# A change to a kernel

A Trainium2 kernel in raw Bass. Each change is traced through the code before it is run; then its result is given, and at the end why.

## The inputs

From the reference program:

~~~python
D_MODEL = 1024
BATCH = 1
SEQ = 512
DEPTH = 1
DEC_BATCH = 1
DEC_SEQ = 512
PAST_LEN = 128
MIX_WIDTH = D_MODEL
MLA_WIDTH = MIX_WIDTH // 2
POOL_WIDTH = MIX_WIDTH - MLA_WIDTH
N_HEADS = 8
QK_NOPE_DIM = 64
QK_ROPE_DIM = 32
QK_HEAD_DIM = QK_NOPE_DIM + QK_ROPE_DIM
V_HEAD_DIM = MLA_WIDTH // N_HEADS
Q_LORA_RANK = D_MODEL // 4
KV_LORA_RANK = D_MODEL // 8
ROPE_THETA = 10000.0
Q_BLOCK = 128
POOL_WINDOWS = (2, 4, 8, 16)
N_POOL_GROUPS = len(POOL_WINDOWS)
POOL_GROUP_DIM = POOL_WIDTH // N_POOL_GROUPS
IN_WIDTH = Q_LORA_RANK + KV_LORA_RANK + QK_ROPE_DIM + POOL_WIDTH
D_FF = 2816
CONV_WIDTH = 3
PLE_DIM = 256
EPS = 1e-6
kernel_name = 'hybrid_mla_pool_encoder'
_drawn_inputs = setup_inputs
def setup_inputs(seed: int = 0) -> dict:
    key = jax.random.key(seed)
    ks = jax.random.split(key, 24)
    f32 = jnp.float32
    def nrm(k, shape, fan_in):
        return jax.random.normal(k, shape, f32) * (fan_in ** -0.5)
    def gain(k, shape):
        return 1.0 + 0.05 * jax.random.normal(k, shape, f32)
    L = DEPTH
    return {
        'x_prompt': jax.random.normal(ks[0], (BATCH, SEQ, D_MODEL), f32),
        'x_sample': jax.random.normal(ks[1], (DEC_BATCH, DEC_SEQ, D_MODEL), f32),
        'p_prompt': jax.random.normal(ks[2], (DEPTH, BATCH, SEQ, PLE_DIM), f32),
        'p_sample': jax.random.normal(ks[3], (DEPTH, DEC_BATCH, DEC_SEQ, PLE_DIM), f32),
        'norm1': gain(ks[4], (L, D_MODEL)),
        'w_in': nrm(ks[5], (L, D_MODEL, IN_WIDTH), D_MODEL),
        'q_a_norm': gain(ks[6], (L, Q_LORA_RANK)),
        'w_q_b': nrm(ks[7], (L, Q_LORA_RANK, N_HEADS, QK_HEAD_DIM), Q_LORA_RANK),
        'kv_a_norm': gain(ks[8], (L, KV_LORA_RANK)),
        'w_kv_b': nrm(ks[9], (L, KV_LORA_RANK, N_HEADS, QK_NOPE_DIM + V_HEAD_DIM), KV_LORA_RANK),
        'pool_w': nrm(ks[10], (L, N_POOL_GROUPS, POOL_GROUP_DIM, POOL_GROUP_DIM), POOL_GROUP_DIM),
        'pool_scale': gain(ks[11], (L, POOL_WIDTH)),
        'w_out': nrm(ks[12], (L, MIX_WIDTH, D_MODEL), MIX_WIDTH),
        'norm2': gain(ks[13], (L, D_MODEL)),
        'w_up': nrm(ks[14], (L, D_MODEL, 2 * D_FF), D_MODEL),
        'conv_w': nrm(ks[15], (L, CONV_WIDTH, 2 * D_FF), CONV_WIDTH),
        'conv_b': 0.02 * jax.random.normal(ks[16], (L, 2 * D_FF), f32),
        'w_down': nrm(ks[17], (L, D_FF, D_MODEL), D_FF),
        'norm3': gain(ks[18], (L, D_MODEL)),
        'w_ple_gate': nrm(ks[19], (L, D_MODEL, D_MODEL), D_MODEL),
        'b_ple_gate': 0.02 * jax.random.normal(ks[20], (L, D_MODEL), f32),
        'w_ple_proj': nrm(ks[21], (L, PLE_DIM, D_MODEL), PLE_DIM),
        'final_norm': gain(ks[22], (D_MODEL,)),
    }
def setup_inputs(seed=0):
    import zlib
    import numpy as np
    out = dict(_drawn_inputs(seed))
    spreads = {}
    factors = {'q_a_norm': 8.0,
     'kv_a_norm': 8.0,
     'conv_b': 18.047,
     'norm3': 200.0,
     'b_ple_gate': 200.0,
     'pool_scale': 8.0,
     'norm2': 6.879,
     'p_prompt': 2.794,
     'p_sample': 2.796,
     'w_ple_gate': 3.976,
     'w_ple_proj': 2.785}
    for name, (base, spread) in spreads.items():
        noise = np.random.default_rng([zlib.crc32(name.encode()), seed]).standard_normal(out[name].shape)
        drawn = base * np.exp(spread * noise) if base else spread * noise
        out[name] = __import__('jax').numpy.asarray(drawn.astype(out[name].dtype))
    for name, factor in factors.items():
        out[name] = (out[name] * factor).astype(out[name].dtype)
    return out
~~~

## The kernel

This version passes the check below. Parts that the changes do not touch are left out, as marked.

~~~python
from contextlib import ExitStack
import numpy as np
import concourse.bass as bass
from concourse import mybir
F32 = mybir.dt.float32
F32R = mybir.dt.float32r
ACT = mybir.ActivationFunctionType
ALU = mybir.AluOpType
AX_X = mybir.AxisListType.X
P = 128
D = 1024
S = 512
NSEQ = 2
KT = D // P
TT = S // P
Q_RANK, KV_RANK, ROPE, NOPE, V_DIM, HEADS = 256, 128, 32, 64, 64, 8
HEAD = NOPE + ROPE
POOL_WINDOWS = (2, 4, 8, 16)
PAD = 8
UB = S + 2 * PAD
FF = 2816
FT = FF // P
NPAIR = FT // 2
EPS = 1e-6
LINE = 16
N1 = 4 * 2 * FT
N2, N3, GQ = N1 + KT, N1 + 2 * KT, N1 + 3 * KT
GKV, PSC, BG = GQ + 2, GQ + 3, GQ + 7
NPAR = BG + KT
T_IN, T_POOL, T_ATT, T_OUT = 0, 6, 9, 17
POOL_TILE = {3: 2, 2: 3, 1: 4, 0: 7}
MIX_BANK = (6, 7, 4, 5, 6, 7, 6, 7)
T_UP = T_OUT + NSEQ * KT
T_DN = T_UP
NU = 7 * NPAIR
T_GATE = T_DN + NU
DN_G = (0, None, 2, None, None, 1, None)
DN_S = (None, 1, None, 2, 0, None, 3)
DN_W = ((0, 0), None, (1, 0), None, None, None, (1, 1))
DN_T = (None, 3, None, 1, 0, 2, None)
DN_FRESH = (0, 1, 4)
DN_ADD = ((1, 4), (1, 0), (0, 4), (0, 4), (0, 0), (1, 4))
X3 = tuple((s, b + m) for s, b in ((1, 0), (0, 4), (0, 0), (1, 4)) for m in range(4))
X3_AT = {v: j for j, v in enumerate(X3)}
# ... lines 45 to 50 stand in the diff
UP_SLOT = {"1": 0, "6": 1, "5": 2, "2": 3, "7": 0, "3": 1, "4": 2}
UP_COUNT = {"2": 1, "1": 2, "6": 3, "5": 4, "7": 5, "3": 6, "4": 7}
ENTRY = ("1", "5", "6", "2", "7", "3", "4")
PIECE = {"1": 0, "2": 4, "b": 8, "3": 12, "5": 16, "6": 20, "7": 24, "4": 28}
WHOLE_DONE = (1, 2, 4, 8)
def encoder(nc, x, p_in, w, y, consts):
    with ExitStack() as ctx:
        def sb(name, shape, dt=F32):
            return ctx.enter_context(nc.sbuf_tensor(name, shape, dt))
        def sem(name):
            return ctx.enter_context(nc.semaphore(name))
        par = sb("par", [P, LINE * -(-NPAR // LINE)])
        XT = sb("XT", [P, NSEQ * KT * S])
        XH = sb("XH", [P, NSEQ, KT, S], F32R)
        XL = sb("XL", [P, NSEQ, KT, S], F32R)
        XS = (1, 0)
        xt = XT[:, :].rearrange("p (s k t) -> p s k t", s=NSEQ, k=KT)
        R = sb("R", [P, NSEQ, S])
        ident = sb("ident", [P, P])
        ones = sb("ones", [P, P])
        WR = sb("WR", [P, 2, KT, P])
        WH = sb("WH", [P, 2, KT, P], F32R)
        WL = sb("WL", [P, 2, KT, P], F32R)
        diag = sb("diag", [P, TT, P])
        edge = sb("edge", [P, 4, 2 * PAD])
        V_COL, R_COL, SSX, NB, FS, FV, FR, HALF, CP = 0, 40, 80, 88, 100, 116, 124, 132, 140
        RS, RC = FS, FV
        col = sb("col", [P, LINE * -(-(CP + 32) // LINE)])
        SF = sb("SF", [P, LINE * -(-5124 // LINE)])
        with ExitStack() as tail:
            TL = tail.enter_context(nc.sbuf_tensor("TL", [P, 14 * D], F32))
        GHL = sb("GHL", [P, 2, 2, NSEQ, S], F32R)
        WDHL = sb("WDHL", [P, 2, 2, D], F32R)
        CHL = sb("CHL", [P, 2, 3, NSEQ, S], F32R)
        RB = sb("RB", [P, S])
        xtok = [v.rearrange("p (a d) -> p a d", a=TT) for v in (SF[:, 0:TT * D], TL[:, 0:TT * D])]
        prow = XT[:, 4096 - 512:4096].rearrange("p (a d) -> p a d", a=4)
        SQ = SF[:, 0:1024].rearrange("p (s t) -> p s t", s=NSEQ)
        SQT = SF[:, 1024:1536]
        ub = SF[:, 1540:1540 + 2 * UB].rearrange("p (s t) -> p s t", s=NSEQ)
# ... lines 91 to 93 left out
        PD = XT[:, 0:4096].rearrange("p (s g t) -> p s g t", s=NSEQ, g=4)
        cs = XT[:, 4096:7168].rearrange("p (c s t) -> p c s t", c=3, s=NSEQ)
# ... lines 96 to 98 left out
        QF = R
# ... lines 100 to 108 left out
        SG = SF[:, 0:2048].rearrange("p (f s t) -> p f s t", f=2, s=NSEQ)
        CV = SF[:, 2048:3072].rearrange("p (s t) -> p s t", s=NSEQ)
# ... lines 111 to 115 left out
        def s1_buf(f):
            return (RB[:, :], R[:, 1, :])[f].rearrange("p (k m) -> p k m", k=4)
        S2 = R[:, 0, :].rearrange("p (k m) -> p k m", k=4)
# ... lines 119 to 143 left out
        ptok = TL[:, 8 * D:10 * D].rearrange("p (s t d) -> p s t d", s=NSEQ, t=TT)
# ... lines 145 to 149 left out
        PH, PL = (CHL[:, :, :, :, :].rearrange("p a c s t -> p (a c s t)")[:, b * D:(b + 2) * D].rearrange("p (k s t) -> p k s t", k=2, s=NSEQ)
# ... lines 151 to 154 left out
        xt_dram = nc.dram_tensor("xt_scratch", (P, NSEQ * KT * S), F32, kind="Internal").ap()
# ... lines 156 to 162 left out
        x_in, wd_in, g_in = lane_in, lane_in[:4], lane_in[4:]
# ... lines 164 to 175 left out
        x_tr, x_hi, x_split, x_sq = sem("x_tr"), sem("x_hi"), sem("x_split"), sem("x_sq")
# ... lines 177 to 182 left out
        chain, diff_ready = ([sem(f"{n}{s}") for s in range(NSEQ)] for n in ("window_steps", "diff_ready"))
# ... lines 184 to 214 left out
        def unit_done(n):
            p, k = divmod(n, NPAIR)
# ... lines 217 to 258 left out
        def windows(eng, g, s, steps, fused):
# ... lines 260 to 266 left out
            for k in range(g + 1):
                left, right = (1, 0) if k == 0 else (1 << (k - 1), 1 << (k - 1))
                lo, hi = lo + left, hi - right
                if g == 0:
                    done(eng.tensor_tensor(mean_u, u[:, PAD - 1:PAD + S - 1], u[:, PAD:PAD + S], ALU.add))
# ... lines 272 to 274 left out
                done(eng.tensor_tensor(nxt[:, lo:hi], cur[:, lo - left:hi - left], cur[:, lo + right:hi + right], ALU.add))
# ... lines 276 to 278 left out
            e0, e1 = (col[:, CP + 2 * PAD * s + PAD * e:CP + 2 * PAD * s + PAD * (e + 1)] for e in range(2))
            done(eng.tensor_tensor(e0, mid[:, 0:PAD], edge[:, g, 0:PAD], ALU.mult))
            done(eng.tensor_tensor(e1, mid[:, S - PAD:S], edge[:, g, PAD:2 * PAD], ALU.mult))
            eng.wait_ge(chain[s], steps)
            if fused:
                done(eng.scalar_tensor_tensor(mean_u, mid, 1.0 / POOL_WINDOWS[g], u[:, PAD:PAD + S],
                                              ALU.mult, ALU.subtract))
            else:
                done(eng.tensor_scalar(mean_u, mid, 1.0 / POOL_WINDOWS[g], 1.0, ALU.mult, ALU.mult))
                eng.wait_ge(chain[s], steps)
                done(eng.tensor_tensor(mean_u, mean_u, u[:, PAD:PAD + S], ALU.subtract))
            eng.wait_ge(chain[s], steps)
            eng.tensor_tensor(PD[:, s, g, 0:PAD], e0, u[:, PAD:2 * PAD], ALU.subtract)
            eng.tensor_tensor(PD[:, s, g, S - PAD:S], e1, u[:, S:S + PAD], ALU.subtract).then_inc(diff_ready[s], 1)
            eng.wait_ge(diff_ready[s], 4 - g)
            return steps
        def wtile(v):
            return v.rearrange("(k p) m -> p k m", p=P)
        @block.sync
        def _(sp):
            sp.dma_start(ident[:, :], consts["ident"]).then_inc(ident_in, 16)
            cols_in = [320, 256, 416 + 3 * P, 416 + 2 * P, 416 + P, 0, None, 128, 416]
            def load_x(s, q):
                cols = slice(q * 2 * P, (q + 1) * 2 * P)
                sp.dma_start(xtok[s][:, :, cols], x[s].rearrange("(t p) d -> p t d", p=P)[:, :, cols]).then_inc(x_in[s * TT + q], 16)
            def first_in(n):
                sp.dma_start(WR[:, n, :, :], wtile(w["w_in"][:, cols_in[n]:cols_in[n] + P])).then_inc(win_in[n], 16)
            load_x(0, 0)
            load_x(0, 1)
            first_in(0)
            load_x(0, 2)
            load_x(0, 3)
            load_x(1, 0)
            load_x(1, 1)
            first_in(1)
            load_x(1, 2)
            load_x(1, 3)
            def load_in(n):
# ... lines 317 to 323 stand in the diff
            sp.wait_ge(x_split, 2 * KT)
            load_in(3)
            for h in (1, 0):
                sp.dma_start(xt_dram[:, h * 4096:(h + 1) * 4096], XT[:, h * 4096:(h + 1) * 4096]).then_inc(xt_spilled[h], 16)
            for n in range(4, T_POOL):
                load_in(n)
            sp.wait_ge(w_lo, T_POOL - 1)
            sp.dma_start(WR[:, slot(T_POOL), 5:8, :], w["pool_w"][1:4].rearrange("g c d -> c g d")).then_inc(poolw_in, 16)
            for n in range(T_POOL + 1, T_ATT):
                load_in(n)
            sp.wait_ge(w_lo, T_ATT - 1)
            sp.dma_start(WR[:, slot(T_ATT), 4:5, :], w["pool_w"][0:1].rearrange("g c d -> c g d")).then_inc(poolw_in, 16)
            for k in range(2):
                sp.dma_start(WR[:, slot(T_ATT), 2 * k:2 * k + 2, 0:HEAD], w["w_q_b"][k * P:(k + 1) * P, 0:2, :]).then_inc(wq_in, 16)
            sp.dma_start(WR[:, slot(T_ATT), 5:7, :], w["w_kv_b"][:, 0:2, :]).then_inc(wkv_in, 16)
            with sp.Fori(1, HEADS // 2) as i:
                sp.wait_ge(w_lo, i * 2 + (T_ATT - 1))
                for k in range(2):
                    sp.dma_start(WR[:, slot(T_ATT), 2 * k:2 * k + 2, 0:HEAD],
                                 w["w_q_b"][k * P:(k + 1) * P, bass.ds(i * 2, 2), :]).then_inc(wq_in, 16)
                sp.wait_ge(w_lo, i * 2 + T_ATT)
                sp.dma_start(WR[:, slot(T_ATT + 1), 0:2, :], w["w_kv_b"][:, bass.ds(i * 2, 2), :]).then_inc(wkv_in, 16)
            def load_out(n):
                m = (n - T_OUT) % KT
                sp.wait_ge(w_lo, n - 1)
                sp.dma_start(WR[:, slot(n), :, :], wtile(w["w_out"][:, m * P:(m + 1) * P])).then_inc(ring_in[slot(n)], 16)
            def load_raw(i, f, r):
                cols = bass.ds(i * 2 * P + (f * P + (r // 2) * FF), P)
                sp.dma_start(quarter(f, r), w["w_up"][4 * P * (r % 2):4 * P * (r % 2 + 1), cols].rearrange("(k p) m -> p k m", p=P)).then_inc(raw_in[f][r % 2], 16)
            def load_first(r):
                sp.dma_start(RAWE[:, r // 2, 4 * (r % 2):4 * (r % 2) + 4, :], w["w_up"][4 * P * (r % 2):4 * P * (r % 2 + 1), (r // 2) * FF:(r // 2) * FF + P].rearrange(
                    "(k p) m -> p k m", p=P)).then_inc(raw_in[0][r % 2], 16)
            def store_x2(piece, s, a, b):
                cols = slice((XS[s] * KT + a) * S, (XS[s] * KT + b) * S)
# ... lines 358 to 446 left out
            def load_down(n):
                p, k = divmod(n, NPAIR)
# ... lines 449 to 456 left out
            def load_g(n):
                p, k = divmod(n, NPAIR)
# ... lines 459 to 511 left out
            for k in range(NSEQ * KT):
# ... lines 513 to 517 left out
                if k == NSEQ * KT - 3:
                    store(0)
            store(1)
            for a in range(3):
                sp.wait_ge(out_done[a], 16 * ((NSEQ * TT + 2 - a) // 3))
        @block.tensor
        def _(pe):
            def x_unit(u):
                s, f = divmod(u, KT)
                pe.wait_ge(x_in[s * TT + f // 2], 16)
                if u >= 5:
                    pe.wait_ge(x_split, u - 4)
                b = x_bank(u)
                for t in range(TT):
                    ins = pe.transpose(b[:, t * P:(t + 1) * P], xtok[s][:, t, f * P:(f + 1) * P], ident[:, :])
                ins.then_inc(x_tr, 1)
            def in_tile(a, s, kts=range(KT), fresh=False):
                n = a + (a >= T_POOL)
                for k in kts:
                    if fresh:
                        pe.wait_ge(x_split, s * KT + k + 1)
                    ins = mm3(pe, ps[2 * (a % 2) + s][:, :], WH[:, slot(n), k, :], WL[:, slot(n), k, :],
                              XH[:, s, k, :], XL[:, s, k, :], k == 0, k == KT - 1)
                    if k == KT - 1:
                        ins.then_inc(acc_ready, 1)
# ... lines 543 to 570 left out
            pe.wait_ge(par_copied, 1)
            pe.transpose(ps[7][:, 0:88], prow[0:88, 0, :], ident[0:88, 0:88])
            pe.transpose(ps[7][:, 88:176], prow[0:88, 1, :], ident[0:88, 0:88])
            pe.wait_ge(gains_in, 16 * 6)
            rest = NPAR - N2
            pe.transpose(ps[7][:, 256:256 + rest], prow[0:rest, 2, :], ident[0:rest, 0:rest]).then_inc(par_tr, 1)
            pe.wait_ge(w_lo, 1)
            for k in range(KT):
                in_tile(0, 0, [k], fresh=True)
                x_unit(5 + k)
            for k in range(KT):
                in_tile(0, 1, [k], fresh=True)
                if k < 3:
                    x_unit(KT + 5 + k)
            for a in range(1, 8):
                if a == 6:
                    for q in range(4):
                        mix(q)
                pe.wait_ge(w_lo, a + (a >= T_POOL) + 1)
                for s in range(NSEQ):
                    if a >= 2:
                        pe.wait_ge(acc_free, 2 * (a - 2) + s + 1)
                    if a == 7:
                        if s == 0:
                            in_tile(a, s, range(4))
                            pe.wait_ge(sq_ready, 4)
                            pe.wait_ge(v_ready, 3)
                            sums(6, 1).then_inc(ss_ready, 1)
                            in_tile(a, s, range(4, KT))
                            pe.wait_ge(mix_hi, 3)
                            spread(B_Q, 4)
                        else:
                            in_tile(a, s, range(6))
                            pe.wait_ge(mix_hi, 4)
# ... lines 605 to 613 stand in the diff
                        spread(B_KV + 1, 5)
                    if a == 6 and s == 0:
                        mix(4)
                        mix(5)
                if a == 2:
                    pe.wait_ge(sq_ready, 2)
                    for s in range(NSEQ):
                        ins = sums(6, s)
                    ins.then_inc(ss_ready, 1)
                if a == 3:
                    pe.wait_ge(r_copied, 2)
                    spread(B_KV, 4)
                if a == 6:
                    pe.wait_ge(mix_hi, 5)
                    pe.wait_ge(sq_ready, 3)
                    sums(6, 0).then_inc(ss_ready, 1)
            def project_q(i, j, free, count):
                s, h = divmod(j, 2)
                if j == 0:
                    pe.wait_ge(w_lo, i * 2 + (T_ATT + 1))
                pe.wait_ge(free, count)
                for k in range(2):
                    ins = mm3(pe, ps[0][:, :], WH[:, slot(T_ATT), 2 * k + h, :], WL[:, slot(T_ATT), 2 * k + h, :],
                              CHL[:, 0, k, s, :], CHL[:, 1, k, s, :], k == 0, k == 1)
                ins.then_inc(q_proj, 1)
            def project_k(i, s, free, count):
                if s == 0:
                    pe.wait_ge(w_lo, i * 2 + (T_ATT + 2))
                pe.wait_ge(free, count)
                bank = 0 if i else (1, 6)[s]
                a, b = kv_place(i)
                ins = mm3(pe, ps[bank][:, :], WH[:, a, b, :], WL[:, a, b, :],
                          CHL[:, 0, 2, s, :], CHL[:, 1, 2, s, :], True, True)
                ins.then_inc(k_proj, 1)
# ... lines 648 to 663 left out
            def scores(i, u):
                j, t = divmod(u, TT)
                s, h = divmod(j, 2)
# ... lines 667 to 820 left out
            def whole(c, ks=range(KT)):
                s, val = divmod(c, 2)
# ... lines 823 to 842 left out
                for kind in STEADY:
                    pe.wait_ge(uw_lo, i * 14 + (base + UP_COUNT[kind]))
                    if kind == "1":
                        pe.wait_ge(conv_done, i * 8 + (before + 1))
                    if kind == "6":
                        pe.wait_ge(conv_done, i * 8 + (before + 4))
                    if kind == "5":
                        pe.wait_ge(conv_done, i * 8 + (before + 3))
                    if kind == "2":
                        pe.wait_ge(m_copied, copy_at(0, i, f, True))
                    if kind == "7":
                        pe.wait_ge(m_summed, sum_at(1, i, f, True))
                    if kind == "4":
                        pe.wait_ge(m_summed, sum_at(2, i, f, True))
                    product(kind, f, UP_SLOT[kind])
            def down(n):
                p, k = divmod(n, NPAIR)
                pe.wait_ge(w_lo, T_DN + n + 1)
                pe.wait_ge(g_lo, n + 1)
                wh, wl = up_w(WH, d_slot(n)), up_w(WL, d_slot(n))
                for m in range(4):
                    if k == 0:
                        if p < 2:
                            pe.wait_ge(conv_done, 4 * FT - 4 * (1 - p))
                        elif p == 2:
                            pe.wait_ge(m_copied, 4 * NPAIR + m + 1)
                        else:
                            pe.wait_ge(dn_free, 4 * (p - 3) + m + 1)
                    ins = mm3(pe, ps[4 * (p % 2) + m][:, :], wh[:, m, :], wl[:, m, :], GH[:, n % 4, :], GL[:, n % 4, :],
                              k == 0 and p in DN_FRESH, k == NPAIR - 1, skip=True)
                    if k == NPAIR - 1:
                        ins.then_inc(dn_ready, 1)
                if k < NPAIR - 1:
# ... lines 876 to 882 stand in the diff
            ins.then_inc(ss_ready, 1)
            whole(0, range(2, KT))
            spread(B_X2 + 1, 5)
            whole(1)
            entry("1")
            whole(2)
            whole(3)
            for kind in ENTRY[1:]:
                entry(kind)
            with pe.Fori(1, NPAIR) as i:
                up(i, 0)
                up(i, 1)
            for n in range(NU - 2):
                down(n)
            pe.wait_ge(sq_sum, 15 + 12)
            sums(6, 0).then_inc(ss_ready, 1)
            for n in range(NU - 2, NU):
                down(n)
            spread(B_X3, 7)
            def gate(k):
                s, m = divmod(k, KT)
                n, c = T_GATE + k, k % 2
                pe.wait_ge(w_lo, n + 1)
                if k >= 2:
                    pe.wait_ge(gz_ready, k - 1)
                else:
                    pe.wait_ge(dn_free, 16 + c + 1)
                for a in range(KT):
                    if m == 0:
                        pe.wait_ge(b_lo, 32 + X3_AT[s, a] + 1)
                    ins = mm3(pe, ps[4 + c][:, :], WH[:, slot(n), a, :], WL[:, slot(n), a, :],
                              XH[:, s, a, :], XL[:, s, a, :], a == 0, a == KT - 1)
                ins.then_inc(gate_ready, 1)
# ... lines 916 to 937 left out
            pe.wait_ge(v_ready, 7)
            pe.wait_ge(sq_sum, 15 + 2 * KT)
            pe.wait_ge(dn_free, 24)
            sums(2, 1).then_inc(ss_ready, 1)
            gate(KT)
            pe.wait_ge(r_copied, 3)
            spread(B_X3 + 1, 3)
            gate(KT + 1)
            pe.wait_ge(r_copied, 4)
            pe.wait_ge(x4_ready, KT)
            turn_x4(0, [0, 1])
            gate(KT + 2)
            gate(KT + 3)
            turn_x4(0, [2, 3])
            for k in range(KT + 4, 2 * KT):
                gate(k)
            pe.wait_ge(x4_ready, 2 * KT)
            turn_x4(1)
        @block.scalar
        def _(act):
            act.dma_start(prow[0:KT, 3, :], w["norm1"].rearrange("(k p) -> k p", p=P)).then_inc(norm1_in, 16)
            small = [("norm2", 8), ("norm3", 8), ("q_a_norm", 2), ("kv_a_norm", 1), ("pool_scale", 4),
                     ("b_ple_gate", 8)]
            r = 0
            for name, k in small:
                act.dma_start(prow[r:r + k, 2, :], w[name].rearrange("(k p) -> k p", p=P)).then_inc(gains_in, 16)
                r += k
            taps = [w["conv_w"][k] for k in range(3)] + [w["conv_b"]]
            for k in range(4):
                h = (k % 2) * 44
                act.dma_start(prow[h:h + 44, k // 2, :], taps[k].rearrange("(k p) -> k p", p=P)).then_inc(taps_in, 16)
            def x_unit(u):
                s, f = divmod(u, KT)
                act.wait_ge(x_tr, u + 1)
# ... lines 972 to 982 stand in the diff
            act.activation(SF[:, 4096:4097], ones[:, 0:1], ACT.Copy)
            act.wait_ge(par_copied, 1)
            for u in range(3):
                x_unit(u)
            act.wait_ge(win_in[0], 16)
            act.wait_ge(rot_done, 2)
            split_w_hi(act, 0, None, 0)
            for u in range(3, 2 * KT):
# ... lines 991 to 998 stand in the diff
            def c_split(c, s):
                act.activation(CHL[:, 0, c, s, :], cs[:, c, s, :], ACT.Copy).then_inc(c_hi, 1)
            def diff_hi(q):
                g, s = 3 - q // 2, q % 2
                act.wait_ge(diff_ready[s], 4 - g)
                if q == 6:
                    act.wait_ge(acc_ready, 16)
                act.activation(diff_pair(q)[0], PD[:, s, g, :], ACT.Copy).then_inc(d_hi, 1)
            def mix_out(q):
                g, s = 3 - q // 2, q % 2
                act.wait_ge(mix_ready, q + 1)
                act.activation(PD[:, s, g, :] if g else XH[:, s, 4, :], ps[MIX_BANK[q]][:, :], ACT.Copy,
                               scale=par[:, PSC + g:PSC + g + 1]).then_inc(mix_hi, 1)
            def keep(q):
                g, s = 3 - q // 2, q % 2
                act.wait_ge(mix_hi, q + 1)
                act.activation(XH[:, s, 4 + g, :], PD[:, s, g, :], ACT.Copy).then_inc(keep_hi, 1)
            def load_hi(n, free, count):
                act.wait_ge(win_in[slot(n)], 16 * (n // 2 + 1 - (n > T_POOL and n % 2 == 0)))
                split_w_hi(act, n, free, count)
            load_hi(2, acc_ready, 2)
            copy_r(B_X, 4)
            copy_r(B_X + 1, 5)
            for s in range(NSEQ):
                act.wait_ge(kr_ready, s + 1)
                for h in range(2):
                    act.activation(KH[NOPE:HEAD, s, h, :], SQ[NOPE:HEAD, s, :], ACT.Copy).then_inc(kr_hi, 1)
            load_hi(3, acc_ready, 4)
            load_hi(4, acc_ready, 6)
            load_hi(5, acc_ready, 8)
            diff_hi(0)
            diff_hi(1)
            act.wait_ge(poolw_in, 16)
            split_w_hi(act, T_POOL, acc_ready, 10, base=5)
# ... lines 1033 to 1037 left out
            for s in range(NSEQ):
# ... lines 1039 to 1048 left out
            for s in range(NSEQ):
# ... lines 1050 to 1062 left out
            def q_split(i, j):
                s, h = divmod(j, 2)
# ... lines 1065 to 1074 left out
            def exponent(i, u):
# ... lines 1076 to 1078 left out
                act.activation(p_buf(i * 16 + u), s_bank(i * 16 + u)[:, :], ACT.Exp,
                               bias=col[:, NB + u % 4:NB + u % 4 + 1],
                               accum_out=col[:, RS + u:RS + u + 1]).then_inc(exp_done, 1)
            def turned(i, u):
                j, t = divmod(u, TT)
# ... lines 1084 to 1221 left out
            act.activation(SQT, xt[:, XS[1], KT - 1, :], ACT.Square).then_inc(x_sq, 1)
# ... lines 1223 to 1233 left out
            def taps_of(q, val, f):
                return col[:, CP + 2 * (2 * q + val) + f:CP + 2 * (2 * q + val) + f + 1]
# ... lines 1236 to 1378 left out
            for n in range(4, NU):
                down_w(n)
                down_g(n)
                p, k = divmod(n, NPAIR)
# ... lines 1383 to 1409 left out
            def finish(tiles):
                for t in tiles:
                    for h in range(2):
# ... lines 1413 to 1416 left out
                        act.activation(SQ[:, h, :], f_bank(g)[:, :], ACT.Square,
                                       accum_out=col[:, FS + g:FS + g + 1]).then_inc(f_sq, 1)
# ... lines 1419 to 1436 left out
        def _(dve):
# ... lines 1438 to 1440 left out
            dve.memset(col[:, HALF:HALF + 8], -0.5).then_inc(consts_set, 1)
            dve.wait_ge(par_tr, 1)
            dve.tensor_copy(par[:, N1:N2], ps[7][:, 0:KT]).then_inc(par_copied, 1)
            dve.wait_ge(par_copied, 1)
            def x_turned(u):
                s, f = divmod(u, KT)
                dve.wait_ge(x_hi, u + 1)
                dve.tensor_copy(xt[:, XS[s], f, :], x_bank(u)[:, :])
            def x_low(u):
                s, f = divmod(u, KT)
                dve.wait_ge(x_hi, u + 1)
                dve.scalar_tensor_tensor(XL[:, s, f, :], x_bank(u)[:, :], par[:, N1 + f:N1 + f + 1],
                                         f32(XH[:, s, f, :]), ALU.mult, ALU.subtract).then_inc(x_split, 1)
            for u in range(3):
                if u not in ACT_TURNED:
                    x_turned(u)
                x_low(u)
            split_w_lo(dve, 0, 0)
            for u in range(3, KT):
                if u not in ACT_TURNED:
                    x_turned(u)
                x_low(u)
            dve.wait_ge(par_tr, 2)
            dve.tensor_copy(par[:, 0:N1], ps[7][:, 0:N1])
            dve.tensor_copy(par[:, N2:NPAR], ps[7][:, 256:256 + NPAR - N2]).then_inc(par_copied, 1)
            for u in range(KT, 2 * KT):
                if u not in ACT_TURNED:
                    x_turned(u)
                x_low(u)
            split_w_lo(dve, 1, 1)
            def mean(out, total, n, done=None):
                dve.tensor_scalar(out, total, 1.0 / n, EPS, ALU.mult, ALU.add).then_inc(done, 1)
            def diagonal(q, cols):
                dve.wait_ge(col_ready, cols)
                if q:
                    dve.wait_ge(rb_ready, q)
# ... lines 1477 to 1483 stand in the diff
            diagonal(B_X + 1, 1)
            for s in range(NSEQ):
                dve.memset(ub[:, s, 0:PAD], 0.0)
                ins = dve.memset(ub[:, s, PAD + S:UB], 0.0)
            ins.then_inc(pads_zero, 1)
            dve.wait_ge(tabs_in, 32)
            def times_r(n, s, out):
                dve.wait_ge(r_copied, s + 1)
                dve.wait_ge(acc_ready, 2 * n + s + 1)
                return dve.tensor_tensor(out, ps[2 * (n % 2) + s][:, :], R[:, s, :], ALU.mult).then_inc(acc_free, 1)
            def mix_low(q):
                s = q % 2
                dve.wait_ge(mix_hi, q + 1)
                dve.scalar_tensor_tensor(XL[:, s, 4, :], ps[MIX_BANK[q]][:, :], par[:, PSC:PSC + 1],
                                         f32(XH[:, s, 4, :]), ALU.mult, ALU.subtract).then_inc(mix_lo, 1)
            def latent(a, c, s):
                times_r(a, s, cs[:, c, s, :])
                dve.wait_ge(acc_free, 2 * a + s + 1)
            def pooled(a, s, done):
                if done:
                    dve.wait_ge(diff_ready[s], done)
                times_r(a, s, ub[:, s, PAD:PAD + S])
            def apply(c, s, gain, bank):
                dve.scalar_tensor_tensor(cs[:, c, s, :], cs[:, c, s, :], par[:, gain:gain + 1], ps[bank][:, :],
                                         ALU.mult, ALU.mult).then_inc(c_applied, 1)
            def latent_low(c, s, count):
                dve.wait_ge(c_hi, count)
                dve.tensor_tensor(CHL[:, 1, c, s, :], cs[:, c, s, :], f32(CHL[:, 0, c, s, :]), ALU.subtract).then_inc(c_lo, 1)
            chained = 0
            for n in range(1):
                if n == 0:
                    for s in range(NSEQ):
                        kr = (w1, w2)[s][:, 0:S]
                        times_r(n, s, kr)
# ... lines 1518 to 1520 left out
                        dve.tensor_tensor(SQT[NOPE:HEAD, :], kr[HEAD:P, :], tab_k[HEAD:P, :], ALU.mult).then_inc(kr_step, 1)
                        dve.tensor_tensor(SQ[NOPE:HEAD, s, :], kr[NOPE:HEAD, :], tab_k[NOPE:HEAD, :], ALU.mult).then_inc(kr_step, 1)
                        dve.wait_ge(kr_step, 2 * s + 2)
                        dve.tensor_tensor(SQ[NOPE:HEAD, s, :], SQ[NOPE:HEAD, s, :], SQT[NOPE:HEAD, :], ALU.add).then_inc(kr_ready, 1)
                    for s in range(NSEQ):
# ... lines 1526 to 1530 left out
            for s in range(NSEQ):
# ... lines 1532 to 1541 left out
            mean(col[:, V_COL + 8:V_COL + 16], ps[6][:, 0:8], KV_RANK, v_ready)
# ... lines 1543 to 1552 left out
            for s in range(NSEQ):
# ... lines 1554 to 1558 left out
            for s in range(NSEQ):
# ... lines 1560 to 1566 left out
            mean(col[:, V_COL + 16:V_COL + 20], ps[6][:, 0:4], Q_RANK, v_ready)
            diagonal(B_Q, 3)
            dve.wait_ge(ss_ready, 3)
            mean(col[:, V_COL + 20:V_COL + 24], ps[6][:, 4:8], Q_RANK, v_ready)
# ... lines 1571 to 1582 left out
            def rotate(i, j):
# ... lines 1584 to 1589 left out
                dve.tensor_tensor(QF[0:HEAD, j % 2, :], ps[0][0:HEAD, :], tab_q[0:HEAD, :], ALU.mult).then_inc(q_step, 1)
                if n:
                    dve.wait_ge(q_rot, n)
                dve.tensor_tensor(QTMP[NOPE:HEAD, :], ps[0][HEAD:P, :], tab_q[HEAD:P, :], ALU.mult).then_inc(qf_ready, 1)
            def add_turned(j):
                dve.wait_ge(q_step, j + 1)
                dve.wait_ge(qf_ready, j + 1)
                dve.tensor_tensor(QF[NOPE:HEAD, j % 2, :], QF[NOPE:HEAD, j % 2, :], QTMP[NOPE:HEAD, :],
                                  ALU.add).then_inc(q_rot, 1)
# ... lines 1599 to 1604 left out
            def q_low(i, j):
                s, h = divmod(j, 2)
# ... lines 1607 to 1609 left out
            def maximum(i, u):
                dve.wait_ge(s_ready, i * 16 + u + 1)
                dve.tensor_reduce(col[:, NB + u % 4:NB + u % 4 + 1], s_bank(i * 16 + u)[:, :], AX_X, ALU.max,
                                  negate=True).then_inc(max_ready, 1)
            def inverse(i, s):
# ... lines 1615 to 1617 left out
                dve.reciprocal(col[:, RC + 8 * s:RC + 8 * s + 8], col[:, RS + 8 * s:RS + 8 * s + 8]).then_inc(rc_ready, 1)
            def scale_rows(i, s):
                dve.wait_ge(o_ready, i * 2 + s + 1)
                dve.wait_ge(rr_copied, i * 2 + s + 1)
                dve.tensor_tensor(RB[:, :], ps[6][:, :], RB[:, :], ALU.mult).then_inc(o_norm, 1)
# ... lines 1623 to 1714 left out
            def add_out(s, m):
                dve.wait_ge(wo_ready, s * KT + m + 1)
                dve.tensor_tensor(xt[:, XS[s], m, :], xt[:, XS[s], m, :], ps[m % 4][:, :], ALU.add).then_inc(x2_ready, 1)
            def norm_x2(s, m):
# ... lines 1719 to 1721 left out
                dve.scalar_tensor_tensor(xt[:, XS[s], m, :], xt[:, XS[s], m, :], par[:, N2 + m:N2 + m + 1], ps[4 + s][:, :],
                                         ALU.mult, ALU.mult).then_inc(t_ready, 1)
# ... lines 1724 to 1730 left out
            def norm2(s):
                dve.wait_ge(ss_ready, 4 + s)
                mean(col[:, V_COL + 24 + 4 * s:V_COL + 28 + 4 * s], ps[6][:, 4 * s:4 * s + 4], D, v_ready)
# ... lines 1734 to 1793 left out
            def add_u2(i, f, steady=True):
                dve.wait_ge(m_done, done_at("6", i, f, steady))
                dve.wait_ge(m_copied, copy_at(0, i, f, steady))
                dve.tensor_tensor(ps[4 * f + 1][:, :], ps[4 * f + 1][:, :], E1[:, f, :], ALU.add).then_inc(m_summed, 1 if steady else 2)
            def add_v(i, f, steady=True):
                dve.wait_ge(m_copied, copy_at(1, i, f, steady))
                dve.wait_ge(m_summed, sum_at(0, i, f, steady))
                dve.tensor_tensor(ps[4 * f + 2][:, :], ps[4 * f + 1][:, :], M5C[:, f, :], ALU.add).then_inc(m_summed, 1 if steady else 2)
            def add_c22(i, f, steady=True):
# ... lines 1803 to 1805 left out
                dve.tensor_tensor(ps[4 * f + 3][:, :], ps[4 * f + 1][:, :], M5C[:, f, :], ALU.add).then_inc(m_summed, 1 if steady else 2)
            def taps_of(q, val, f):
                return col[:, CP + 2 * (2 * q + val) + f:CP + 2 * (2 * q + val) + f + 1]
            def tap_left(i, f, c):
# ... lines 1810 to 1812 left out
                dve.scalar_tensor_tensor(out[:, 1:S], ps[4 * f + bank][:, 0:S - 1], taps_of(0, val, f), out[:, 1:S],
                                         ALU.mult, ALU.add).then_inc(tap0, 1)
            def tap_right(i, f, c):
# ... lines 1816 to 1818 left out
                dve.scalar_tensor_tensor(out[:, 0:S - 1], ps[4 * f + bank][:, 1:S], taps_of(2, val, f), out[:, 0:S - 1],
                                         ALU.mult, ALU.add).then_inc(conv_done, 1)
            def product(i, f, s):
                dve.wait_ge(silu_done, i * 4 + (2 * f + s + 1))
                dve.wait_ge(conv_done, i * 8 + (4 * f + (4, 2)[s]))
                dve.tensor_tensor(SG[:, f, s, :], SG[:, f, s, :], CV[:, s, :], ALU.mult).then_inc(g_ready, 1)
# ... lines 1825 to 1928 left out
            def sum_u2(m):
                dve.wait_ge(dn_ready, 4 + m + 1)
                dve.wait_ge(m_copied, 4 * NPAIR + m + 1)
                dve.tensor_tensor(ps[4 + m][:, :], ps[4 + m][:, :], M1C[:, m, :], ALU.add).then_inc(m_summed, 1)
            def add_down(j):
                g, m = divmod(j, 4)
# ... lines 1935 to 1943 left out
                dve.tensor_tensor(xt[:, XS[s], base + m, :], xt[:, XS[s], base + m, :], ps[4 * (1 - g % 2) + m][:, :],
                                  ALU.add).then_inc(dn_free, 1)
            def x3_low(j):
                s, m = X3[j]
                dve.wait_ge(b_hi, 32 + j + 1)
                dve.scalar_tensor_tensor(XL[:, s, m, :], xt[:, XS[s], m, :], par[:, N3 + m:N3 + m + 1], f32(XH[:, s, m, :]),
                                         ALU.mult, ALU.subtract).then_inc(b_lo, 1)
# ... lines 1951 to 1954 left out
            for n in range(4, NU):
                down_wl(n)
                down_gl(n)
                p, k = divmod(n, NPAIR)
# ... lines 1959 to 1976 left out
            def gate(k):
                s, m = divmod(k, KT)
# ... lines 1979 to 1982 left out
                dve.tensor_tensor(GZ[:, c, :], ps[4 + c][:, :], R[:, s, :], ALU.mult).then_inc(gz_ready, 1)
# ... lines 1984 to 1987 left out
                dve.tensor_tensor(GS[c], ps[c][:, :], GS[c], ALU.mult).then_inc(gp_ready, 1)
                dve.wait_ge(gp_ready, k + 1)
                dve.tensor_tensor(xt[:, XS[s], m, :], xt[:, XS[s], m, :], GS[c], ALU.add).then_inc(x4_ready, 1)
                if k + 2 < 2 * KT:
                    ple_low(k + 2)
            def finish(tiles):
                def stats(t):
                    dve.wait_ge(f_sq, 2 * t + 2)
                    dve.tensor_tensor(col[:, FV + t:FV + t + 1], col[:, FS + 2 * t:FS + 2 * t + 1],
                                      col[:, FS + 2 * t + 1:FS + 2 * t + 2], ALU.add).then_inc(f_sum, 1)
                    dve.wait_ge(f_sum, t + 1)
                    mean(col[:, FV + t:FV + t + 1], col[:, FV + t:FV + t + 1], D, f_v)
                stats(tiles[0])
                for t in tiles:
# ... lines 2002 to 2006 left out
                    for h in range(2):
                        cols = slice(h * S, (h + 1) * S)
                        dve.scalar_tensor_tensor(OT[:, t % 3, cols], f_bank(2 * t + h)[:, :],
                                                 col[:, FR + t:FR + t + 1], gain_row[:, cols], ALU.mult, ALU.mult).then_inc(f_out, 1)
            def norm3(s):
                dve.wait_ge(ss_ready, 6 + s)
                mean(col[:, V_COL + 32 + 4 * s:V_COL + 36 + 4 * s], ps[2 if s else 6][:, 4 * s:4 * s + 4], D, v_ready)
# ... lines 2014 to 2038 left out
        def _(pool):
            def rot_columns(n, k):
                q = ROPE // 2
                pool.tensor_scalar(WR[:, slot(n), 0:k, HEAD:HEAD + q], WR[:, slot(n), 0:k, HEAD - q:HEAD], -1.0, 1.0,
                                   ALU.mult, ALU.mult).then_inc(rot_done, 1)
                pool.tensor_copy(WR[:, slot(n), 0:k, HEAD + q:P], WR[:, slot(n), 0:k, NOPE:NOPE + q]).then_inc(rot_done, 1)
            def root(q, n, count):
                pool.wait_ge(v_ready, count)
                pool.tensor_tensor(col[:, R_COL + 4 * q:R_COL + 4 * q + n], col[:, V_COL + 4 * q:V_COL + 4 * q + n],
                                   col[:, HALF:HALF + n], ALU.pow).then_inc(col_ready, 1)
# ... lines 2049 to 2053 left out
            for s in range(NSEQ):
                pool.wait_ge(acc_free, 2 + s + 1)
                pool.tensor_tensor(SQ[:, s, :], cs[:, 2, s, :], cs[:, 2, s, :], ALU.mult).then_inc(sq_ready, 1)
# ... lines 2057 to 2065 left out
            def add_turned(n):
                pool.wait_ge(q_step, n + 1)
                pool.wait_ge(qf_ready, n + 1)
                pool.tensor_tensor(QF[NOPE:HEAD, n % 2, :], QF[NOPE:HEAD, n % 2, :], QTMP[NOPE:HEAD, :],
                                   ALU.add).then_inc(q_rot, 1)
# ... lines 2071 to 2079 left out
            for s in range(NSEQ):
                pool.wait_ge(acc_free, 10 + s + 1)
                pool.tensor_tensor(SQ[:, s, :], cs[:, 0, s, :], cs[:, 0, s, :], ALU.mult).then_inc(sq_part, 1)
            pool.wait_ge(wq_in, 32)
            rot_columns(T_ATT, 4)
            for s in range(NSEQ):
# ... lines 2086 to 2088 left out
                pool.tensor_tensor(SQT, cs[:, 1, s, :], cs[:, 1, s, :], ALU.mult).then_inc(sq_part, 1)
                pool.wait_ge(sq_part, s + 3)
                pool.tensor_tensor(SQ[:, s, :], SQ[:, s, :], SQT, ALU.add).then_inc(sq_ready, 1)
# ... lines 2092 to 2105 left out
            def row_diagonals(i, s):
# ... lines 2107 to 2109 left out
                for h in range(2):
                    for t in range(TT):
                        c = RC + 8 * s + 4 * h + t
                        ins = pool.tensor_scalar(DR[h][:, t * P:(t + 1) * P], ident[:, :], col[:, c:c + 1], 1.0,
                                                 ALU.mult, ALU.mult)
# ... lines 2115 to 2137 left out
            def squares(s, m, ready, count, done):
                pool.wait_ge(ready, count)
                pool.tensor_tensor(SQT, xt[:, XS[s], bass.ds(m, 1), :], xt[:, XS[s], bass.ds(m, 1), :], ALU.mult).then_inc(sq_mul, 1)
                pool.wait_ge(sq_mul, done)
                pool.tensor_tensor(SQ[:, s, :], SQ[:, s, :], SQT, ALU.add).then_inc(sq_sum, 1)
                pool.wait_ge(sq_sum, done)
# ... lines 2144 to 2146 left out
            def place_taps(i, first=False):
                if not first:
                    pool.wait_ge(conv_done, i * 8)
                pool.tensor_copy(col[:, CP:CP + 16].rearrange("p (k f) -> p k f", f=2),
# ... lines 2151 to 2154 left out
            with pool.Fori(0, KT) as m:
                squares(0, m, x2_ready, m + 1, m + 1)
# ... lines 2157 to 2160 left out
            combine(s1_buf(1), quarter(1, 2), quarter(1, 3), ALU.add, 2, step=2)
# ... lines 2162 to 2164 left out
            with pool.Fori(0, KT - 1) as m:
                squares(1, m, x2_ready, m + (KT + 1), m + (KT + 1))
# ... lines 2167 to 2172 left out
            def up_sums(i, f):
# ... lines 2174 to 2177 left out
                combine(s1_buf(f), quarter(f, 2), quarter(f, 3), ALU.add, n + (base + 1))
# ... lines 2179 to 2194 left out
            def s_pair(i):
                pool.wait_ge(g_ready, i * 4 + 4)
                sum_s(SB[:, 0, :], SG[:, 0, 0, :], SG[:, 1, 0, :], ALU.add, i * 4 + 2)
# ... lines 2198 to 2229 left out
            for j in range(NSEQ * KT):
                s = X3[j][0]
                pool.wait_ge(x3_sq, j + 1)
                pool.tensor_tensor(SQ[:, s, :], SQ[:, s, :], sq3[j % 2], ALU.add).then_inc(sq_sum, 1)
# ... lines 2234 to 2237 left out
            for t in range(NSEQ * TT):
                pool.wait_ge(f_v, t + 1)
                pool.tensor_tensor(col[:, FR + t:FR + t + 1], col[:, FV + t:FV + t + 1], col[:, HALF:HALF + 1],
# ... lines 2241 to 2255 left out
def kernel(**inputs):
# ... lines 2257 to 2268 left out
    y = [nc.dram_tensor(f"out_{i}", (S, D), F32, kind="ExternalOutput").ap() for i in range(NSEQ)]
    encoder(nc, x, p_in, w, y, consts)
    r = _run(nc, [arrays], core_ids=[0])
    return tuple(r.results[0][f"out_{i}"].reshape(1, S, D) for i in range(NSEQ))
~~~

## The check

Each version is built for the chip and then run in the instruction-level simulator with its race detector on. The run must end, and the outputs must be finite and agree with the reference within bounds. A version can fail by a data race, a semaphore race, a deadlock, NaN or inf, wrong values, a read of memory that it has not written, or a refusal by the build. The simulator fills memory that was never written with NaN and refuses most reads of bytes that still belong to an earlier tile.

## Change 1, to the kernel above

~~~diff
--- before.py
+++ after.py
@@ -45,6 +45,7 @@
 X3_ADDED = tuple(b + m for b in (5, 13, 17, 21) for m in range(4))
 B_X, B_KV, B_Q, B_X2, B_X3 = 0, 2, 4, 6, 8
 ACT_TURNED = (1, 3, 5, 7, 9)
+ACT_SQUARES = 5
 BANK = {"1": 0, "2": 0, "6": 1, "7": 1, "4": 1, "5": 2, "3": 2}
 FRESH = ("1", "6", "5")
 STEADY = ("1", "6", "5", "2", "7", "3", "4")
@@ -317,7 +318,7 @@
                 sp.wait_ge(w_lo, n - 1)
                 sp.dma_start(WR[:, slot(n), :, :], wtile(w["w_in"][:, cols_in[n]:cols_in[n] + P])).then_inc(win_in[slot(n)], 16)
             load_in(2)
-            sp.wait_ge(x_sq, 2 * TT)
+            sp.wait_ge(x_sq, ACT_SQUARES)
             sp.dma_start(tab_q, consts["rope_q"]).then_inc(tabs_in, 16)
             sp.dma_start(tab_k, consts["rope_k"]).then_inc(tabs_in, 16)
             sp.dma_start(edge[:, :, :], consts["pool_edge"].partition_broadcast(P)).then_inc(edge_in, 16)
@@ -605,9 +606,9 @@
                             spread(B_Q + 1, 5)
                             in_tile(a, s, range(6, KT))
                     elif (a, s) in ((1, 1), (2, 0)):
-                        in_tile(a, s, range(6 if s else 2))
+                        in_tile(a, s, range(3 if s else 2))
                         spread(B_X + 1 - s, 5 - s)
-                        in_tile(a, s, range(6 if s else 2, KT))
+                        in_tile(a, s, range(3 if s else 2, KT))
                     else:
                         in_tile(a, s)
                     if a == 4 and s == 1:
@@ -876,7 +877,7 @@
                     ins.then_inc(dn_tile, 1)
             whole(0, range(0, 2))
             pe.wait_ge(sq_sum, 2 * KT - 1)
-            pe.wait_ge(x_sq, 2 * TT + 1)
+            pe.wait_ge(x_sq, ACT_SQUARES + 1)
             for t in range(TT):
                 pe.matmul(ps[6][:, TT + t:TT + t + 1], SQ[:, 1, t * P:(t + 1) * P], ones[:, 0:1], start=True, stop=False)
                 ins = pe.matmul(ps[6][:, TT + t:TT + t + 1], SQT[:, t * P:(t + 1) * P], ones[:, 0:1], start=False, stop=True)
@@ -972,11 +973,12 @@
                 if u in ACT_TURNED:
                     act.activation(xt[:, XS[s], f, :], x_bank(u)[:, :], ACT.Copy)
                 act.activation(XH[:, s, f, :], x_bank(u)[:, :], ACT.Copy, scale=par[:, N1 + f:N1 + f + 1]).then_inc(x_hi, 1)
-            def squares(s):
-                for t in range(TT):
+            def squares(rows):
+                for row in rows:
+                    s, t = divmod(row, TT)
                     act.wait_ge(x_in[s * TT + t], 16)
-                    if s + t:
-                        act.wait_ge(x_sq, s * TT + t)
+                    if row:
+                        act.wait_ge(x_sq, row)
                     act.activation(SF[:, 4096:5120], xtok[s][:, t, :], ACT.Square,
                                    accum_out=col[:, SSX + s * TT + t:SSX + s * TT + t + 1]).then_inc(x_sq, 1)
             act.wait_ge(consts_set, 1)
@@ -991,8 +993,7 @@
                 x_unit(u)
             act.wait_ge(win_in[1], 16)
             split_w_hi(act, 1, None, 0)
-            squares(0)
-            squares(1)
+            squares(range(ACT_SQUARES))
             def copy_r(q, bank):
                 act.wait_ge(rb_ready, q + 1)
                 act.activation(R[:, q % 2, :], ps[bank][:, :], ACT.Copy).then_inc(r_copied, 1)
@@ -1477,7 +1478,15 @@
                 for t in range(TT):
                     ins = dve.tensor_scalar(diag[:, t, :], ident[:, :], col[:, R_COL + 4 * q + t:R_COL + 4 * q + t + 1], None, ALU.mult)
                 ins.then_inc(diag_ready, 1)
-            dve.wait_ge(x_sq, 2 * TT)
+            for row in range(ACT_SQUARES, NSEQ * TT):
+                s, t = divmod(row, TT)
+                dve.wait_ge(x_in[row], 16)
+                if row > ACT_SQUARES:
+                    dve.wait_ge(x_split, NSEQ * KT + row - ACT_SQUARES)
+                dve.tensor_tensor_reduce(R[:, :, :].rearrange("p s t -> p (s t)"), xtok[s][:, t, :], xtok[s][:, t, :], 1.0, 0.0,
+                                         ALU.mult, ALU.add, col[:, SSX + row:SSX + row + 1]).then_inc(x_split, 1)
+            dve.wait_ge(x_split, NSEQ * KT + NSEQ * TT - ACT_SQUARES)
+            dve.wait_ge(x_sq, ACT_SQUARES)
             mean(col[:, V_COL:V_COL + 8], col[:, SSX:SSX + 8], D, v_ready)
             split_w_lo(dve, 2, 2)
             diagonal(B_X, 1)
~~~

### Trace

1. Hunks in order.
- Hunk 1 adds `ACT_SQUARES = 5`.
- Hunk 2: the `sp` wait before the `tab_q`, `tab_k` and `edge` DMAs drops from `x_sq` 8 to 5.
- Hunk 3: PE tile (1,1) is cut at k=3 instead of 6. Banks 3 and 4 are involved; tile (2,0) stays cut at 2.
- Hunk 4: the PE wait on `x_sq` goes from 9 to 6, before `SQT` is read.
- Hunk 5: the ACT `squares` takes a list of rows.
- Hunk 6: ACT runs rows 0..4.
- Hunk 7: DVE runs rows 5..7 with `tensor_tensor_reduce`. It reads `xtok[1]`, writes `R` and `col[SSX+5..7]`, and increments `x_split`; then two waits come before `mean`.

2. Counts of `x_sq`. ACT rows 0..4 give 1..5. Row 0 has no self wait; row 1 waits 1; row 4 has `s, t = divmod(4, 4)` = (1, 0) and waits 4. The only other printed increment is `act.activation(SQT, ...).then_inc(x_sq, 1)`, which gives 6. Printed waits are 5 (`sp`), 5 (DVE) and `ACT_SQUARES + 1` = 6 (PE). No printed wait still asks for 8 or 9, so the counts agree.

3. Counts of `x_split`. `x_low(0..15)` gives 16. Row 5 waits only for `x_in[5]` and raises it to 17; row 6 waits 16+6-5 = 17 and raises it to 18; row 7 waits 18 and raises it to 19. The closing wait is 16+8-5 = 19. Could an older wait be met by a new increment? Printed older waits are `u - 4` (at most 6, for u = 10, since `x_unit(KT + 5 + k)` with k<3 reaches u=15 and hence 11), `s * KT + k + 1` (at most 16) and `2 * KT` = 16. That first figure needs correcting: u goes to 15, so the largest is 11. All are at most 16. Both kinds of increment come from DVE, whose queue the Trainium skill's PSUM page calls strict FIFO. Increments 17..19 come behind `x_low(15)` there, so 16 still means the sixteen splits.

4. Does DVE see the whole of row t? `load_x(s, q)` loads a quarter of the columns for all tokens, so `x_in[5]` covers only columns 256..511 of sequence 1, while `xtok[1][:, 1, :]` spans all 1024. That looks short. Earlier on DVE, however, `x_low(15)` does `dve.wait_ge(x_hi, 16)`. ACT raises `x_hi` to 16 after `act.wait_ge(x_tr, u + 1)` with u=15, and PE raises `x_tr` after waiting `x_in[s * TT + f // 2]` for every s and f. PE therefore observed all eight loads at 16 before that point, and the chain reaches row 5. ACT's row 4 rests on the same chain.

5. The operands. `R` is [128, 2, 512], flattened to 1024, F32. `xtok[1][:, t, :]` is [128, 1024] F32, and the accumulator is [128, 1]. All are in SBUF and start at partition 0, so both tensor inputs share a quadrant and the Vector hang rule does not apply. The output is products `1.0*x*x` and the accumulation is an add from 0.0, the same row sum as ACT's `Square` with `accum_out`. The Trainium skill does not give this instruction's signature; the printed arguments form a consistent set of scale, seed, two ops and an accumulator.

6. `R` as scratch. Is it live then? Its later users are `copy_r` on ACT, `times_r`, `QF`, the S1/S2 views and DVE's `gate`. `copy_r` waits `rb_ready`, which follows PE's `spread`, which needs the diagonals DVE builds. Those follow `col_ready`, which follows `v_ready` from `mean`, which follows `dve.wait_ge(x_split, 19)`. So all three writes have completed before ACT writes `R`. Between rows, the waits 17 and 18 order the write-after-write. No printed line uses `R` before row 5.

7. `mean` reads `col[SSX:SSX+8]`. Columns 80..84 come from ACT, closed by `dve.wait_ge(x_sq, 5)`. Columns 85..87 come from DVE, closed by the 19 wait, which also covers the same-engine read-after-write that the Vector page warns about. Each column has one writer, and neighbouring columns are different bytes.

8. Source lifetimes. Rows 0..3 live in `SF[:, 0:4096]`. DVE's `memset` of `ub` comes after its `x_sq` 5 wait, so ACT's reads are finished. Rows 4..7 live in `TL[:, 0:4096]`, over which `GHL` is later placed because `tail` closes. ACT's first printed `KH` write waits `kr_ready`, which DVE raises after `mean`, so that order holds even if `KH` lies there.

9. The `sp` wait at 5. It now proves that ACT's scratch `SF[:, 4096:5120]`, `xtok[0]` and row 4 are done with, but nothing about rows 5..7. Could `tab_q` or `tab_k` land on `TL[:, 1024:4096]` while DVE reads it? The placement is in lines left out. They are unlikely to be in `XT`, because the tables are loaded before the spill to `xt_scratch`. `SF` is sized to 5124, beyond the 5120 end of the square scratch, which would suit tables at the end of `SF`, covered by `x_sq` 5; that is only an inference. `edge` is its own buffer. No printed line shows a clash, so this stays the open risk.

10. The PE cut at 3. Tile (1,1) accumulates in `ps[2*1+1]` = bank 3; `spread(B_X, 4)` writes bank 4 between k=2 and k=3. The groups occupy different banks, and `acc_ready` still rises only at k=7. Does bank 4 still hold an x unit? The diagonals come after all `x_low` on DVE, so every unit has been read.

11. Deadlock for the earlier `spread`. PE stops at (1,1) k=3 for the diagonals. DVE needs `x_sq` 5, its own rows, `split_w_lo(dve, 2, 2)` and Pool's root. The tile 2 split on ACT is `load_hi(2, acc_ready, 2)`, and `acc_ready` reaches 2 with tile 0, already finished. `load_in(2)` precedes the changed `sp` wait and asks `w_lo` for 1. Nothing in that chain asks for the end of tile (1,1), so PE proceeds. Tile (2,0) waits for `w_lo` 3, given before `diagonal(B_X, 1)`.

12. ACT after row 4 goes to `load_hi(2, ...)` and then `copy_r`. Neither relied on the three removed squares other than through `x_sq`, whose waits were all lowered together. Hunk 4: at 6 the `SQT` square is complete, and only that increment can lift 5 to 6.

13. Weighing. The counts close, the scratch `R` closes at the `x_split` 19 wait, and the partial `x_in` wait closes through `x_hi` 16. The riskiest new access is DVE's read of `xtok[1]` rows 5..7 against later writers. The visible writers are behind `mean`; the table DMA alone is not shown to be elsewhere, and a data race there would be the failure if it were. The legality of `tensor_tensor_reduce` is a smaller risk. The forecast is that the version will pass.

Verdict before the run: it passes the check (chance of passing: 79 in 100).

### Result

The version passed the check. It also gave the right result on a Trainium2 chip.

## Why change 1 passed

A near version deadlocked:

~~~text
DeadlockException: Deadlock detected!
simulate(): machine quiescent with 56 timeline(s) still parked — deadlock:
  core 0 I-190: parked on SemWait { wait: SyncWait { sync_type: semaphore, id: 223, ant_name: Some("uw_lo"), wait_mode: sem_ge_imm, wait_value: Some(12), wait_reg: None }, receive_overhead_ns: 0 }
  core 0 I-2846: parked on SemWait { wait: SyncWait { sync_type: semaphore, id: 150, ant_name: Some("x_sq"), wait_mode: sem_ge_imm, wait_value: Some(9), wait_reg: None }, receive_overhead_ns: 29 }
[cut]
~~~

From that version to this one:

~~~diff
--- before.py
+++ after.py
@@ -878,5 +878,5 @@
             whole(0, range(0, 2))
             pe.wait_ge(sq_sum, 2 * KT - 1)
-            pe.wait_ge(x_sq, 2 * TT + 1)
+            pe.wait_ge(x_sq, ACT_SQUARES + 1)
             for t in range(TT):
                 pe.matmul(ps[6][:, TT + t:TT + t + 1], SQ[:, 1, t * P:(t + 1) * P], ones[:, 0:1], start=True, stop=False)
~~~

The place most easily broken is the count of `x_sq`. Change 1 moves three of the eight sum-of-squares rows from ACT to DVE, and the DVE rows increment `x_split`. ACT therefore raises `x_sq` only five times in `squares(range(ACT_SQUARES))`. The `ACT.Square` into `SQT` adds one more, so the printed increments end at 6. A wait for more than the increments that can ever arrive never ends; that rule follows from the printed `wait_ge` and `then_inc` lines and is borne out by the message.

The near version kept `pe.wait_ge(x_sq, 2 * TT + 1)`, which is 9. Its message shows exactly that: I-2846 is parked on `x_sq` with wait value 9. The only line that differs is this wait. I-190, parked on `uw_lo` for 12, is likely downstream of the stalled PE; the message does not say so.

With `ACT_SQUARES + 1` the wait asks for 6. Since the five rows alone give 5, the value 6 can be met only after the `SQT` square has completed, so the wait is reachable and still guards the matmuls that read `SQT`. In the kernel before the change, eight rows plus one gave 9, so the old constant was right there.

DVE's read of its own columns is closed by `dve.wait_ge(x_split, NSEQ * KT + NSEQ * TT - ACT_SQUARES)`, which is 19.

The trace in hindsight. The forecast was right. Step 2 decided it: five rows plus `SQT` give 6, against printed waits of 5, 5 and 6. Step 12 adds that 6 still proves `SQT`.

Step 3's "at most 6, for u = 10" is false: u reaches 15, giving 11, as that step itself corrects. Step 9's "SF is sized to 5124" is false: `LINE * -(-5124 // LINE)` is 5136.

Step 9 guessed where `tab_q` and `tab_k` lie, on left-out lines. Steps 6 and 10 lean on the unprinted `spread` and `x_bank`, and step 8 covers only the printed `KH` write, wherever `KH` lies.

The run reports no race from the earlier table DMA and no refusal of `tensor_tensor_reduce`, which settles the open doubts of steps 5 and 9 for this version; the chip also gave the right result.

To carry over. When some increments of a counting semaphore move to another engine and another semaphore, recount the total that can still arrive and check each remaining wait on it, including ones far downstream: it must be reachable, and must still imply the last write it guards.
